# A change to a kernel

A Trainium2 kernel in Tile. Each change is traced through the code before it is run; then its result is given, and at the end why.

## The inputs

From the reference program:

~~~python
D_MODEL = 1024
BATCH = 1
SEQ = 1024
DEPTH = 1
CTX_LEN = 256
GRID_W = 64
D_MIX = D_MODEL
D_ATTN = D_MIX // 2
D_CONV = D_MIX - D_ATTN
HEAD_DIM = 64
N_Q_HEADS = D_ATTN // HEAD_DIM
N_KV_HEADS = 2
GROUP = N_Q_HEADS // N_KV_HEADS
ROPE_AXIS_DIM = HEAD_DIM // 2
ROPE_THETA = 10000.0
Q_BLOCK = 128
CONV_WIDTH = 31
CONV_PAD = (CONV_WIDTH - 1) // 2
EPS = 1e-6
Q_LO, Q_HI = 0, D_ATTN
K_LO, K_HI = Q_HI, Q_HI + N_KV_HEADS * HEAD_DIM
V_LO, V_HI = K_HI, K_HI + N_KV_HEADS * HEAD_DIM
ZA_LO, ZA_HI = V_HI, V_HI + D_ATTN
GLU_LO, GLU_HI = ZA_HI, ZA_HI + 2 * D_CONV
ZC_LO, ZC_HI = GLU_HI, GLU_HI + D_CONV
D_IN = ZC_HI
kernel_name = "hybrid_gqa_conformer_prefix_dit_layer"
_drawn_inputs = setup_inputs
def setup_inputs(seed: int = 0) -> dict:
    key = jax.random.key(seed)
    ks = jax.random.split(key, 20)
    nrm = jax.random.normal
    f32 = jnp.float32
    return {
        "x": nrm(ks[0], (BATCH, SEQ, D_MODEL), f32),
        "c": nrm(ks[1], (BATCH, D_MODEL), f32),
        "ctx": nrm(ks[2], (BATCH, CTX_LEN, D_MODEL), f32),
        "c_ctx": nrm(ks[3], (D_MODEL,), f32),
        "w_mod": nrm(ks[4], (DEPTH, D_MODEL, 3 * D_MODEL), f32) * D_MODEL ** -0.5,
        "b_mod": nrm(ks[5], (DEPTH, 3 * D_MODEL), f32) * 0.02,
        "norm_w": 1.0 + 0.05 * nrm(ks[6], (DEPTH, D_MODEL), f32),
        "w_in": nrm(ks[7], (DEPTH, D_MODEL, D_IN), f32) * D_MODEL ** -0.5,
        "q_norm_w": 1.0 + 0.05 * nrm(ks[8], (DEPTH, HEAD_DIM), f32),
        "k_norm_w": 1.0 + 0.05 * nrm(ks[9], (DEPTH, HEAD_DIM), f32),
        "conv_w": nrm(ks[10], (DEPTH, CONV_WIDTH, D_CONV), f32) * CONV_WIDTH ** -0.5,
        "conv_b": nrm(ks[11], (DEPTH, D_CONV), f32) * 0.02,
        "conv_ln_w": 1.0 + 0.05 * nrm(ks[12], (DEPTH, D_CONV), f32),
        "conv_ln_b": nrm(ks[13], (DEPTH, D_CONV), f32) * 0.02,
        "w_pw": nrm(ks[14], (DEPTH, D_CONV, D_CONV), f32) * D_CONV ** -0.5,
        "b_pw": nrm(ks[15], (DEPTH, D_CONV), f32) * 0.02,
        "w_out": nrm(ks[16], (DEPTH, D_MIX, D_MODEL), f32) * D_MIX ** -0.5,
    }
def setup_inputs(seed=0):
    import zlib
    import numpy as np
    out = dict(_drawn_inputs(seed))
    spreads = {}
    factors = {'ctx': 6.54,
     'b_mod': 3.93,
     'norm_w': 3.327,
     'q_norm_w': 8.0,
     'k_norm_w': 8.0,
     'conv_b': 8.0,
     'conv_ln_w': 4.802,
     'conv_ln_b': 8.0,
     'b_pw': 8.0}
    for name, (base, spread) in spreads.items():
        noise = np.random.default_rng([zlib.crc32(name.encode()), seed]).standard_normal(out[name].shape)
        drawn = base * np.exp(spread * noise) if base else spread * noise
        out[name] = __import__('jax').numpy.asarray(drawn.astype(out[name].dtype))
    for name, factor in factors.items():
        out[name] = (out[name] * factor).astype(out[name].dtype)
    return out
~~~

## The kernel

This version passes the check below. Parts that the changes do not touch are left out, as marked.

~~~python
from contextlib import ExitStack
import numpy as np
import concourse.bass as bass
import concourse.tile as tile
from concourse import mybir
from concourse.masks import make_identity
F32 = mybir.dt.float32
F32R = mybir.dt.float32r
BF16 = mybir.dt.bfloat16
AF = mybir.ActivationFunctionType
ALU = mybir.AluOpType
AX = mybir.AxisListType
PSUM = bass.MemoryType.PSUM
DRAM = bass.MemoryType.DRAM
P = 128
D = 1024
S = 1024
CTX = 256
NK = 8
DH = 64
KEYS = S + CTX
NKT = KEYS // P
CW = 31
PAD = (CW - 1) // 2
EPS = 1e-6
Q0, K0, ZA0, A0, G0, ZC0 = 0, 512, 768, 1280, 1792, 2304
ORDER = {
    "qa00": 0.0, "qb00": 1.04, "ma00": 2.04, "mb00": 2.2, "mc00": 2.74, "ex00": 3.76, "qa01": 3.85, "qb01": 4.53,
    "ma01": 4.67, "qa10": 4.92, "mb01": 5.68, "mc01": 5.74, "ex01": 6.68, "ma10": 7.84, "qb10": 7.85, "tr00": 9.04,
    "hi00": 9.12, "mb10": 9.25, "mc10": 9.58, "qa11": 10.61, "tr01": 10.82, "lo00": 11.28, "ex10": 11.29,
    "ra01": 11.91, "ma11": 11.95, "qb11": 12.11, "mb11": 12.21, "tr02": 12.52, "ra02": 12.61, "tr03": 12.72,
    "mc11": 12.89, "ex11": 13.94, "tr04": 14.13, "hi01": 14.29, "ra03": 15.32, "hi02": 15.33, "rz0": 15.73,
    "lo01": 16.12, "hi04": 16.52, "tr10": 16.57, "lo04": 16.94, "hi10": 17.07, "lo10": 17.18, "tr11": 17.88,
    "tr12": 18.15, "lo02": 18.2, "ra11": 18.85, "ra12": 19.38, "hi11": 19.67, "tr13": 19.76, "pv00": 19.87,
    "hi12": 19.92, "pv01": 19.97, "gs0": 19.98, "tr14": 20.25, "hi03": 20.45, "ra13": 20.56, "lo03": 21.12,
    "hi14": 22.35, "lo14": 23.44, "pv02": 23.58, "pv03": 24.18, "lo11": 25.13, "pv04": 25.21, "ol0": 25.34,
    "lo12": 25.5, "ad0": 26.34, "hi13": 26.94, "pv10": 27.39, "pv11": 27.57, "lo13": 28.72, "rz1": 29.84,
    "pv12": 30.43, "pv13": 30.65, "gs1": 30.74, "pv14": 31.13, "ol1": 32.16, "gt": 32.99, "ad1": 33.15, "mu": 33.33,
    "mh": 35.48, "ml": 36.74,
}
PERIOD = 13.4
ORDER0 = "qa00"
QTAG = {1: "acc", 2: "t", 3: "acc"}
QP = (-2.0, -1.99), (3.9, 3.91), (7.09, 7.19)
QN = 1.32, 7.57, 8.5
QS = 6.0, 11.0, 13.45
QT = 4.0
TAP, AHEAD = 1.33, 3.0
NPT = 0, 5, 5, 5
MODE = "DRRRD"
TAIL = 15 * PERIOD
CLOSE = 14
LN = 21.19, 23.45, 23.51, 27.61, 30.37, 30.38
SILU = 24.23
FIN = [], [(0, 0)], [(0, 1)], [(0, 2), (0, 3), (0, 4)]
OA = 23.31, 25.5, 31.35
WP = 8
MODF = 3
TLO = ['dp', 'pp', 'pp', 'dd', 'dd', 'dd', 'pd', 'dd']
START = (
    "L0 X0 L1 Q0 C0 W0 X1 Q1 L2 D0 Q2 R2 R0 L3 L4 Q3 R3 S0 | R1 C1 P00 P10 U00 W1 Q5 D1 M00 Q6 Q7 Q4 U10 R5 R4 R6 "
    "P20 R7 C2 M10 T3 P01 P11 V D2 U01 M01 P21 U11 C3 L5 M11 T4 D3 U20 C4 T5 U21 M21 M20 D4 L6 P30 U30 M30 C5 S1 "
    "P31 D5 T6 U31 L7 M31 P40 P50 U40 P41 M40 U41 C6 T7 D6 U50 M41 C7 P60 P51 D7 U51 U60 M50 P61 U61 M60 M51 P70 "
    "U70 P71 M61 U71 M70 M71"
)
class Layer:
    def __init__(self, ctx, tc, a):
        self.tc, self.nc, self.a = tc, tc.nc, a
        pool = lambda name, **kw: ctx.enter_context(tc.tile_pool(name=name, **kw))
        self.cst = pool("cst", bufs=1)
        self.big = pool("big", bufs=34)
        self.e5 = pool("e5", bufs=4)
        self.wk = pool("wk", bufs=8)
        self.sm = pool("sm", bufs=6)
        self.dram = pool("dram", bufs=1, space=DRAM)
        self.conv_queue, self.tap_queue = [], []
        self.t_pe = self.t_dve = 0.0
    def b4(self, shape, name, dt=F32):
        return self.big.tile(shape, dt, tag="b", name=name)
    def w2(self, shape, name, dt=F32):
        return self.wk.tile(shape, dt, tag="w", name=name)
    def small(self, shape, name, tag, bufs=4):
        return self.sm.tile(shape, F32, tag=tag, name=name, bufs=bufs)
    def bank(self, tag, name, dt=F32):
        raise NotImplementedError
    def split(self, hi, lo, src, hi_on="act", lo_on="dve"):
        nc = self.nc
        if hi_on == "act":
            nc.scalar.activation(hi, src, AF.Copy)
        else:
            nc.vector.tensor_copy(out=hi, in_=src)
        eng = nc.gpsimd if lo_on[0] == "p" else nc.vector
        eng.tensor_sub(out=lo, in0=src, in1=hi.bitcast(F32))
    def rstd(self, out, ss, scale):
        nc = self.nc
        n = out.shape[1]
        nc.vector.tensor_scalar(out=out, in0=ss, scalar1=scale, scalar2=EPS, op0=ALU.mult, op1=ALU.add)
        nc.gpsimd.tensor_tensor(out=out, in0=out, in1=self.mhalf[:, 0:n], op=ALU.pow)
    def pace(self, pe, dve):
        self.t_pe += pe
        for _ in range(round(pe / 5)):
            if self.tap_queue:
                self.tap_queue.pop(0)[1]()
        while self.conv_queue and self.t_dve + TAP <= self.t_pe + AHEAD:
            self.conv_queue.pop(0)()
            self.t_dve += TAP
        self.t_dve = max(self.t_dve, self.t_pe) + dve
    def setup(self):
        nc, a, cst = self.nc, self.a, self.cst
        row = lambda ap, n: ap.rearrange("o (r f) -> (o r) f", f=P)[0:n]
        crow = self.w2([16, P], "crow")
        brow = self.w2([24, P], "brow")
        nc.sync.dma_start(out=crow[0:8], in_=row(a["c"], 8))
        nc.scalar.dma_start(out=crow[8:16], in_=a["c_ctx"].rearrange("(r f) -> r f", f=P))
        nc.scalar.dma_start(out=brow[0:16], in_=row(a["b_mod"], 16))
        nc.scalar.dma_start(out=brow[16:24], in_=row(a["norm_w"], 8))
        self.ident = ident = cst.tile([P, P], F32, name="ident")
        make_identity(nc, ident)
        self.identr = cst.tile([P, P], F32R, name="identr")
        nc.vector.tensor_copy(out=self.identr, in_=ident)
        self.mhalf = cst.tile([P, 16], F32, name="mhalf")
        nc.gpsimd.memset(self.mhalf, -0.5)
        self.ones = cst.tile([P, P], F32, name="ones")
        nc.gpsimd.memset(self.ones, 1.0)
        pc = self.bank("t", "pc")
        nc.tensor.transpose(out=pc[:, 0:16], in_=crow, identity=ident[0:16, 0:16])
        self.sc = sc = cst.tile([P, 16], F32, name="sc")
        nc.scalar.activation(sc, pc[:, 0:16], AF.Silu)
        self.chl = chl = cst.tile([P, NK, 4], F32R, name="chl")
        cv = chl.rearrange("p k (s w) -> p w s k", w=2)
        scv = sc.rearrange("p (s k) -> p s k", s=2)
        nc.vector.tensor_copy(out=cv[:, 0], in_=scv)
        nc.vector.tensor_sub(out=cv[:, 1], in0=scv, in1=cv[:, 0].bitcast(F32))
        pb = self.bank("t", "pb")
        nc.tensor.transpose(out=pb[:, 0:24], in_=brow, identity=ident[0:24, 0:24])
        self.bcol = bcol = cst.tile([P, 24], F32, name="bcol")
        nc.vector.tensor_copy(out=bcol[:, 0:8], in_=pb[:, 0:8])
        nc.vector.tensor_scalar(out=bcol[:, 8:16], in0=pb[:, 8:16], scalar1=1.0, scalar2=None, op0=ALU.add)
        nc.vector.tensor_copy(out=bcol[:, 16:24], in_=pb[:, 16:24])
        self.modc = cst.tile([P, NK, 4], F32, name="modc")
    def vectors(self):
        nc, a, cst = self.nc, self.a, self.cst
        row = lambda ap, n: ap.rearrange("o (r f) -> (o r) f", f=P)[0:n]
        vrow = self.w2([16, P], "vrow")
        cwrow = self.w2([CW, 512], "cwrow")
        for i, n in enumerate(("conv_b", "conv_ln_w", "conv_ln_b", "b_pw")):
            nc.sync.dma_start(out=vrow[4 * i:4 * i + 4], in_=row(a[n], 4))
        nc.sync.dma_start(out=cwrow, in_=a["conv_w"].rearrange("o w c -> (o w) c"))
        pw = self.bank("t", "pcw")
        for b in range(4):
            nc.tensor.transpose(out=pw[:, b * 32:b * 32 + CW], in_=cwrow[:, b * P:(b + 1) * P],
                                identity=self.ident[0:CW, 0:CW])
        nc.tensor.transpose(out=pw[:, 128:144], in_=vrow, identity=self.ident[0:16, 0:16])
        self.cw = cst.tile([P, 4, 32], F32, name="cw")
        nc.vector.tensor_copy(out=self.cw[:, :, 0:CW],
                              in_=pw[:, 0:128].rearrange("p (b w) -> p b w", w=32)[:, :, 0:CW])
        self.vcol = cst.tile([P, 16], F32, name="vcol")
        nc.vector.tensor_copy(out=self.vcol, in_=pw[:, 128:144])
    def tables(self):
        nc, a, cst = self.nc, self.a, self.cst
        wq = cst.tile([P, DH], F32, name="wq")
        self.wkn = wk = cst.tile([P, DH], F32, name="wkn")
        nc.sync.dma_start(out=wq, in_=a["q_norm_w"].partition_broadcast(P))
        nc.sync.dma_start(out=wk, in_=a["k_norm_w"].partition_broadcast(P))
        cs = self.b4([P, 2, 8, DH], "cs")
        nc.sync.dma_start(out=cs, in_=a["rope"].rearrange("s (t p) d -> p s t d", p=P))
        nc.vector.tensor_scalar(out=wq, in0=wq, scalar1=1.0 / 8.0, scalar2=None, op0=ALU.mult)
        self.tq = self.b4([P, 2, 8, DH], "tq")
        self.tk = self.b4([P, 2, 8, DH], "tk")
        for t, w in ((self.tk, wk), (self.tq, wq)):
            nc.gpsimd.tensor_mul(out=t.rearrange("p s t d -> p (s t) d"), in0=cs.rearrange("p s t d -> p (s t) d"),
                                 in1=w.unsqueeze(1).broadcast_to([P, 16, DH]))
    def w_stage(self, src, cols, name, h):
        st = self.b4([P, 4, 256], f"{name}s{h}")
        o = 0
        for c0, w in cols:
            self.nc.sync.dma_start(out=st[:, :, o:o + w],
                                   in_=src[h * 512:(h + 1) * 512, c0:c0 + w].rearrange("(k p) n -> p k n", p=P))
            o += w
        return st
    def w_split(self, st, name, shape=(P, 4, 256), **on):
        hi = self.b4(list(shape), f"{name}h", F32R)
        lo = self.b4(list(shape), f"{name}l", F32R)
        self.split(hi, lo, st, **on)
        return hi, lo
    def load_w(self, src, cols, name, **on):
        hl = []
        for h in range(2):
            st = self.w_stage(src, cols, name, h)
            hl.append(self.w_split(st, f"{name}{h}", **on))
        return [x[0] for x in hl], [x[1] for x in hl]
    def mod_load(self, j):
        nc = self.nc
        wm = self.a["w_mod"][0]
        cols = [(j * P, P), (D + j * P, P)]
        if j >= MODF:
            self.wms[j] = [self.w_stage(wm, cols, f"wm{j}", h) for h in range(2)]
            return
        self.wms[j] = []
        for h in range(2):
            st = self.e5.tile([P, 4, 256], F32, tag="e", name=f"wm{j}{h}")
# ... lines 202 to 205 left out
    def mod_split(self, j):
        hl = [self.w_split(st, f"wm{j}{h}", lo_on=TLO[j][h]) for h, st in enumerate(self.wms[j])]
        self.wms[j] = [x[0] for x in hl], [x[1] for x in hl]
    def mod_mm(self, j):
        nc = self.nc
        parts = j >= MODF
        n = 4 if parts else 2
        self.rows = rows = self.bank("m", f"mrow{j}")
        ws = self.wms.pop(j)
        scv = self.sc.rearrange("p (s k) -> p s k", s=2)
        for k in range(NK):
            for i, w in enumerate(ws if parts else (ws,)):
                nc.tensor.matmul(rows[0:n, 0:256], lhsT=self.chl[:, k, :] if parts else scv[:, :, k],
                                 rhs=w[k // 4][:, k % 4, :], start=k == 0 and i == 0,
                                 stop=k == NK - 1 and (i == 1 or not parts))
    def mod_cols(self, j):
# ... lines 222 to 230 left out
        if parts:
            mt = self.small([P, 4], f"mt{j}", "mt", 2)
            nc.vector.tensor_reduce(out=mt, in_=mc[:, 0:8].rearrange("p (a w) -> p a w", w=2), axis=AX.X, op=ALU.add)
        else:
            mt = mc
# ... lines 236 to 238 left out
        nc.vector.tensor_scalar(out=self.modc[:, j, 2:4], in0=mt[:, 2:4], scalar1=c[:, 8 + j:9 + j],
                                scalar2=c[:, 16 + j:17 + j], op0=ALU.add, op1=ALU.mult)
    def gate(self):
        nc, a = self.nc, self.a
        acc = self.b4([P, D], "gacc")
        ws = []
        def load(k):
            ws.append(self.b4([P, D], f"wg{k}"))
            nc.sync.dma_start(out=ws[k], in_=a["w_mod"][0, k * P:(k + 1) * P, 2 * D:3 * D])
        def add(k):
            if k == 0:
                nc.vector.tensor_scalar(out=acc, in0=ws[k], scalar1=self.sc[:, 0:1], scalar2=None, op0=ALU.mult)
            else:
                nc.vector.scalar_tensor_tensor(out=acc, in0=ws[k], scalar=self.sc[:, k:k + 1], in1=acc, op0=ALU.mult,
                                               op1=ALU.add)
        def total():
            self.gb = self.b4([P, D], "gb")
            nc.sync.dma_start(out=self.gb, in_=a["b_mod"][:, 2 * D:3 * D].partition_broadcast(P))
            for h in range(2):
                ps = self.bank("t", f"gps{h}")
                sl = slice(h * 512, (h + 1) * 512)
                nc.tensor.matmul(ps, lhsT=self.ones, rhs=acc[:, sl], start=True, stop=True)
                nc.vector.tensor_add(out=self.gb[:, sl], in0=ps, in1=self.gb[:, sl])
        return [lambda k=k: (load(k), add(k)) for k in range(NK)] + [total]
    def load_tokens(self, src, n, name):
        xs = []
        for t in range(n):
            x = self.b4([P, D], f"{name}{t}")
            self.nc.sync.dma_start(out=x, in_=src[t * P:(t + 1) * P, :])
            xs.append(x)
        return xs
    def norm_stats(self, x):
        junk = self.wk.tile([P, D], BF16, tag="w", name="junk")
        ss = self.small([P, 1], "ss", "ss")
        self.nc.scalar.activation(junk, x, AF.Square, accum_out=ss)
        r = self.small([P, 1], "rs", "rs")
        self.rstd(r, ss, 1.0 / D)
        return r
    def norm_tokens(self, xs):
        for x in xs:
            r = self.norm_stats(x)
            self.nc.vector.tensor_scalar(out=x, in0=x, scalar1=r, scalar2=None, op0=ALU.mult)
        return xs
    def turn_x(self, j, h):
        self.tp[j, h] = tp = self.bank("t", f"xt{j}{h}")
        for i in range(4):
            self.nc.tensor.transpose(out=tp[:, i * P:(i + 1) * P], in_=self.xs[h * 4 + i][:, j * P:(j + 1) * P],
                                     identity=self.ident)
    def make_u(self, j, h):
        if h == 0:
            self.uh.append(self.b4([P, S], f"uh{j}", F32R))
            self.ul.append(self.b4([P, S], f"ul{j}", F32R))
        u = self.w2([P, 512], f"u{j}{h}")
        self.nc.scalar.activation(u, self.tp[j, h], AF.Identity, bias=self.modc[:, j, 0:1], scale=self.modc[:, j, 2:3])
        sl = slice(h * 512, (h + 1) * 512)
        self.split(self.uh[j][:, sl], self.ul[j][:, sl], u, hi_on="dve", lo_on=("dve", "pool")[h])
    def make_uctx(self):
# ... lines 296 to 298 left out
        for h in range(2):
            hi = self.b4([P, 4, CTX], f"uch{h}", F32R)
            lo = self.b4([P, 4, CTX], f"ucl{h}", F32R)
            for jj in range(2):
                tp = self.bank("t", f"ct{h}{jj}")
                u = self.w2([P, 2, CTX], f"uc{h}{jj}")
                for i in range(2):
# ... lines 306 to 309 left out
                    nc.scalar.activation(u[:, i], tp[:, i * CTX:(i + 1) * CTX], AF.Identity,
                                         bias=self.modc[:, j, 1:2], scale=self.modc[:, j, 3:4])
                sl = slice(jj * 2, jj * 2 + 2)
                self.split(hi[:, sl], lo[:, sl], u, hi_on="dve")
            self.ch.append(hi)
            self.cl.append(lo)
    def mm_T(self, acc, w, c, k, first, last, halves=(0, 1)):
        nc = self.nc
        hs, ls = w
        wh, wl = hs[k // 4][:, k % 4, c:c + P], ls[k // 4][:, k % 4, c:c + P]
        steps = [(wh, self.uh), (wh, self.ul), (wl, self.uh)]
        for i, (ww, uu) in enumerate(steps):
            for h in halves:
                nc.tensor.matmul(acc[h], lhsT=ww, rhs=uu[k][:, h * 512:(h + 1) * 512],
                                 start=first and i == 0, stop=last and i == 2)
    def proj_T(self, w, c, name):
        acc = [self.bank("acc", f"{name}{h}") for h in range(2)]
        for k in range(NK):
            self.mm_T(acc, w, c, k, k == 0, k == NK - 1)
        return acc
    def proj_tok(self, w, g, name, ctx=False, tag="acc"):
        acc = self.bank(tag, name)
        for t in range(2):
            self.mm_tok(acc, w, g, t, ctx)
        return acc.rearrange("p (t n) -> p t n", t=2)
    def mm_tok(self, acc, w, g, t, ctx=False):
        hs, ls = w
        for k in range(NK):
            if ctx:
                uh, ul = (u[k // 4][:, k % 4, t * P:(t + 1) * P] for u in (self.ch, self.cl))
            else:
                sl = slice((2 * g + t) * P, (2 * g + t + 1) * P)
                uh, ul = self.uh[k][:, sl], self.ul[k][:, sl]
            wh, wl = hs[k // 4][:, k % 4, :], ls[k // 4][:, k % 4, :]
            for i, (x, y) in enumerate(((uh, wh), (uh, wl), (ul, wh))):
                self.nc.tensor.matmul(acc[:, t * 256:(t + 1) * 256], lhsT=x, rhs=y, start=k == 0 and i == 0,
                                      stop=k == NK - 1 and i == 2)
    def glu(self, b, pa, pg):
        nc = self.nc
        up = self.e5.tile([P, S + 2 * PAD], F32, tag="e", name=f"up{b}")
# ... lines 350 to 355 left out
        st = {}
        npt = NPT[b]
        cw, bias = self.cw[:, b], self.vcol[:, b:1 + b]
        def tap2(w):
            if w == CW - npt:
                st["y2"] = self.b4([P, S], f"yz{b}")
            for o in (0, 512):
                y2 = st["y2"][:, o:o + 512]
                if w == CW - npt:
                    nc.scalar.activation(y2, up[:, w + o:w + o + 512], AF.Identity, scale=cw[:, w:w + 1], bias=bias)
                else:
                    t = self.w2([P, 512], f"ct{b}{w}{o}")
                    nc.scalar.activation(t, up[:, w + o:w + o + 512], AF.Copy, scale=cw[:, w:w + 1])
                    nc.gpsimd.tensor_add(out=y2, in0=y2, in1=t)
        def tap(w):
            if w == 0:
                while self.tap_queue and self.tap_queue[0][0] == b:
                    self.tap_queue.pop(0)[1]()
                st["y"] = self.py.tile([P, S], F32, tag="y", name=f"yp{b}") if b < 3 else self.b4([P, S], f"y{b}")
# ... lines 375 to 378 left out
            if w == 0 and npt == 0:
                nc.vector.tensor_scalar(out=y, in0=up[:, 0:S], scalar1=cw[:, 0:1], scalar2=bias, op0=ALU.mult,
                                        op1=ALU.add)
            else:
                nc.vector.scalar_tensor_tensor(out=out, in0=up[:, w:w + S], scalar=cw[:, w:w + 1],
                                               in1=y if w else st["y2"], op0=ALU.mult, op1=ALU.add)
            if last:
                self.y.append(out)
        for w in range(CW - npt, CW):
            self.tap_queue.append((b, lambda w=w: tap2(w)))
        for w in range(CW - npt):
            self.conv_queue.append(lambda w=w: tap(w))
    def silu_zc(self, b, acc):
        nc = self.nc
        z = self.b4([P, S], f"zc{b}")
        for h in range(2):
            nc.scalar.activation(z[:, h * 512:(h + 1) * 512], acc[h], AF.Silu)
        nc.sync.dma_start(out=self.zc_d[:, b, :], in_=z)
    def ln_stats(self, g, t):
        nc = self.nc
        if t == 0:
            self.ns[g] = self.e5.tile([P, 2, 512], F32, tag="e", name=f"n{g}")
        tp = self.bank("t", f"yt{g}{t}")
        for b in range(4):
            nc.tensor.transpose(out=tp[:, b * P:(b + 1) * P],
                                in_=self.y[b][:, (2 * g + t) * P:(2 * g + t + 1) * P], identity=self.ident)
        n = self.ns[g][:, t]
        nc.scalar.activation(n, tp, AF.Copy)
        st = self.small([P, 6], "bst", "bst")
        nc.vector.bn_stats(out=st, in_=n)
        self.mv[g, t] = mv = self.small([P, 3], "bmv", "bmv")
        nc.vector.bn_aggr(out=mv[:, 0:2], in_=st)
        self.rstd(mv[:, 2:3], mv[:, 1:2], 1.0)
    def ln_norm(self, g):
        for t in range(2):
            n, mv = self.ns[g][:, t], self.mv[g, t]
            self.nc.vector.tensor_scalar(out=n, in0=n, scalar1=mv[:, 0:1], scalar2=mv[:, 2:3], op0=ALU.subtract,
                                         op1=ALU.mult)
    def ln_swish(self, g):
        nc = self.nc
        self.zcr[g] = self.b4([P, 4, 256], f"zcr{g}")
        nc.sync.dma_start(out=self.zcr[g], in_=self.zc_d[:, :, g * 256:(g + 1) * 256])
        sh = self.b4([P, 4, 256], f"sh{g}", F32R)
        sl = self.b4([P, 4, 256], f"sl{g}", F32R)
        for bb in range(2):
            tp = self.bank("t", f"nt{g}{bb}")
            s = self.w2([P, 2, 256], f"s{g}{bb}")
            for i in range(2):
                b = 2 * bb + i
                for t in range(2):
                    nc.tensor.transpose(out=tp[:, i * 256 + t * P:i * 256 + (t + 1) * P],
                                        in_=self.ns[g][:, t, b * P:(b + 1) * P], identity=self.ident)
                nc.scalar.activation(s[:, i], tp[:, i * 256:(i + 1) * 256], AF.Silu,
                                     bias=self.vcol[:, 8 + b:9 + b], scale=self.vcol[:, 4 + b:5 + b])
            self.split(sh[:, 2 * bb:2 * bb + 2], sl[:, 2 * bb:2 * bb + 2], s)
        self.s[g] = sh, sl
    def pointwise(self, g, wp):
        nc = self.nc
        sh, sl = self.s[g]
        hi = self.b4([P, 4, 256], f"mch{g}", F32R)
        lo = self.b4([P, 4, 256], f"mcl{g}", F32R)
        for ob in range(2):
            acc = self.pw_bank(g, ob)
            m = self.w2([P, 2, 256], f"m{g}{ob}")
            hi_w, lo_w = wp[ob]
            for i in range(2):
                o = acc[:, i * 256:(i + 1) * 256]
                for kb in range(4):
                    wh, wl = hi_w[:, kb, i * P:(i + 1) * P], lo_w[:, kb, i * P:(i + 1) * P]
                    for q, (x, y) in enumerate(((wh, sh), (wh, sl), (wl, sh))):
                        nc.tensor.matmul(o, lhsT=x, rhs=y[:, kb, :], start=kb == 0 and q == 0,
                                         stop=kb == 3 and q == 2)
                b = 2 * ob + i
                nc.vector.scalar_tensor_tensor(out=m[:, i], in0=o, scalar=self.vcol[:, 12 + b:13 + b],
                                               in1=self.zcr[g][:, b], op0=ALU.add, op1=ALU.mult)
            self.split(hi[:, 2 * ob:2 * ob + 2], lo[:, 2 * ob:2 * ob + 2], m)
        self.mc[g] = hi, lo
    def norm_rope(self, ps, nh, g, table, name):
        nc = self.nc
        n = 2 * nh
        w = n * DH
        pv = ps.rearrange("p t (h d) -> p t h d", d=DH)
        sq = self.w2([P, 2, nh, DH], f"{name}sq")
        nc.scalar.activation(sq, pv, AF.Square)
        ss = self.small([P, 16], "qss", "qss")[:, 0:n]
        nc.vector.tensor_reduce(out=ss, in_=sq.rearrange("p t h d -> p (t h) d"), axis=AX.X, op=ALU.add)
        r = self.small([P, 16], "qr", "qr")[:, 0:n]
        self.rstd(r, ss, 1.0 / DH)
        out = self.w2([P, n, DH], f"{name}o")
        if table is None:
            for t in range(2):
                nc.vector.tensor_mul(out=out[:, t * nh:(t + 1) * nh], in0=pv[:, t],
                                     in1=self.wkn.unsqueeze(1).broadcast_to([P, nh, DH]))
        else:
            t1 = self.w2([P, 2, nh, DH], f"{name}t1")
            t2 = self.w2([P, 2, nh, DH], f"{name}t2")
            for i, t in enumerate((t1, t2)):
                nc.vector.tensor_mul(out=t, in0=pv, in1=table[:, i, 2 * g:2 * g + 2, :].unsqueeze(2)
                                     .broadcast_to([P, 2, nh, DH]))
            ov, v1, v2 = (x.rearrange(s, s=2, e=16) for x, s in (
                (out, "p h (x s e) -> p s (h x) e"), (t1, "p t h (x s e) -> p s (t h x) e"),
                (t2, "p t h (x s e) -> p s (t h x) e")))
            for s in range(2):
                nc.gpsimd.tensor_add(out=ov[:, s], in0=v1[:, s], in1=v2[:, 1 - s])
        nc.gpsimd.tensor_mul(out=out, in0=out, in1=r.unsqueeze(2).broadcast_to([P, n, DH]))
        return out
    def kv(self, g, ps, ctx=False):
        nc = self.nc
        kt0 = 2 * g
        vs = ps[:, :, 128:256].rearrange("p t (h d) -> p t h d", d=DH)
        vd = self.v[:, kt0:kt0 + 2]
        nc.scalar.activation(vd[:, :, :, 0, :], vs, AF.Copy)
        nc.vector.tensor_sub(out=vd[:, :, :, 1, :], in0=vs, in1=vd[:, :, :, 0, :].bitcast(F32))
        k = self.norm_rope(ps[:, :, 0:128], 2, g, None if ctx else self.tk, f"k{g}")
        kd = self.b4([P, 4, 2, 2, DH], f"kd{g}", F32R)
        kb = k.unsqueeze(2).broadcast_to([P, 4, 2, DH])
        nc.scalar.activation(kd[:, :, 0], kb, AF.Copy)
        nc.vector.tensor_sub(out=kd[:, :, 1], in0=kb, in1=kd[:, :, 0].bitcast(F32))
        for kvh in range(2):
            tp = self.bank("t", f"kt{g}{kvh}", F32R)
            for w in range(2):
                for t in range(2):
                    nc.tensor.transpose(out=tp[:, w * 256 + t * P:w * 256 + (t + 1) * P],
                                        in_=kd[:, 2 * t + kvh, w].rearrange("p s d -> p (s d)"),
                                        identity=self.identr)
            nc.scalar.activation(self.kT[kvh][:, :, kt0 * P:(kt0 + 2) * P],
                                 tp.bitcast(F32).rearrange("p (w n) -> p w n", w=2), AF.Copy)
    def q(self, c, g, ps):
        return self.norm_rope(ps, 4, g, self.tq, f"q{c}{g}")
    def q_split(self, c, g, x):
        hl = self.b4([P, 8, 2, DH], f"hl{c}{g}", F32R)
        self.split(hl[:, :, 0], hl[:, :, 1], x)
        return hl
    def q_turn(self, c, g, hl, hp):
        nc = self.nc
        if hp == 0:
            self.qT[c].append(self.b4([P, 4, 256], f"qT{c}{g}", F32R))
        tp = self.bank("t", f"qt{c}{g}{hp}", F32R)
        for i in range(2):
            for t in range(2):
                nc.tensor.transpose(out=tp[:, i * 256 + t * P:i * 256 + (t + 1) * P],
                                    in_=hl[:, 4 * t + 2 * hp + i].rearrange("p s d -> p (s d)"),
                                    identity=self.identr)
        nc.scalar.activation(self.qT[c][g][:, 2 * hp:2 * hp + 2], tp.bitcast(F32).rearrange("p (w n) -> p w n", w=2),
                             AF.Copy)
    def silu_za(self, c, gp, accs):
        nc = self.nc
        z = self.b4([P, 4, 256], f"za{c}{gp}")
        for i, acc in enumerate(accs):
            nc.scalar.activation(z[:, 2 * i:2 * i + 2], acc, AF.Silu)
        nc.sync.dma_start(out=self.za_d[:, 4 * gp:4 * gp + 4, c * 256:(c + 1) * 256], in_=z)
    def op_q(self, u, t, part):
        nc, st = self.nc, self.st[u]
        g, h = u
        qt, kT = self.qT[h // 4][g], self.kT[h // 4]
        s0 = t * KEYS
        own = ((0, 512), (512, 512)) if t == 0 else ((256, 512), (768, 512))
        shared = ((1024, 256),) if t == 0 else ((0, 256),)
        before = [self.s_use[t], self.s_use[1 - t]] if part else [self.s_use[t]]
        for k0, n in shared if part else own:
            for w in range(2):
                mm = nc.tensor.matmul(self.s5[:, s0 + k0:s0 + k0 + n], lhsT=qt[:, h % 4, t * P:(t + 1) * P],
                                      rhs=kT[:, w, k0:k0 + n], start=w == 0, stop=w == 1)
                self.s_deps("PE", mm, [x for x in before if x])
        st["q", t, part] = mm.ins
    def s_deps(self, eng, ins, needs):
        tc = self.tc
        for x in needs:
            tc.add_manual_dep(ins.ins, x.name, self.sync_dep, reason="banks of s5")
        for e in ("PE", "DVE", "ACT"):
            if e != eng:
                tc.declare_no_dep(ins.ins, group="s5" + e, keep=needs, reason="other banks of s5")
        tc.add_to_no_dep_group("s5" + eng, ins.ins)
    def op_ma(self, u, t):
        st = self.st[u]
        st["nm", t] = nm = self.small([P, 3], "nm", "nm")
        r = self.nc.vector.reduce_max(out=nm[:, 0:1], in_=self.s5[:, 1536 * t:1536 * t + 1024], axis=AX.X, negate=True)
        self.s_deps("DVE", r, [st["q", t, 0]])
    def op_mb(self, u, t):
        st = self.st[u]
        r = self.nc.vector.reduce_max(out=st["nm", t][:, 1:2], in_=self.s5[:, 1024 + 256 * t:1280 + 256 * t],
                                      axis=AX.X, negate=True)
        self.s_deps("DVE", r, [st["q", t, 1]])
    def op_mc(self, u, t):
        nm = self.st[u]["nm", t]
        self.nc.vector.tensor_tensor(out=nm[:, 2:3], in0=nm[:, 0:1], in1=nm[:, 1:2], op=ALU.min)
    def op_ex(self, u, t):
        nc, st = self.nc, self.st[u]
        if "z" not in st:
            st["z"] = self.small([P, 2], "z", "z")
        st["e", t] = e = self.e5.tile([P, KEYS], F32, tag="e", name=f"e{u[0]}{u[1]}{t}")
        ex = nc.scalar.activation(e, self.s5[:, t * KEYS:(t + 1) * KEYS], AF.Exp, bias=st["nm", t][:, 2:3],
                                  accum_out=st["z"][:, t:t + 1])
        self.s_deps("ACT", ex, [st["q", t, 0], st["q", t, 1]])
        self.s_use[t] = ex.ins
    def op_tr(self, u, k):
        nc, st = self.nc, self.st[u]
        st["T", k] = tp = self.bank("t", f"pt{u[0]}{u[1]}{k}")
        for i in range(2):
            for t in range(2):
                nc.tensor.transpose(out=tp[:, i * 256 + t * P:i * 256 + (t + 1) * P],
                                    in_=st["e", t][:, (2 * k + i) * P:(2 * k + i + 1) * P], identity=self.ident)
    def op_ra(self, u, k):
        if MODE[k] == "D":
            return
        st = self.st[u]
        st["p", k] = self.b4([P, 2, 512], f"p{u[0]}{u[1]}{k}", F32R)
        st["raw", k] = raw = self.w2([P, 512], f"raw{u[0]}{u[1]}{k}")
        self.nc.scalar.activation(raw, st["T", k], AF.Copy)
        st["T", k] = raw
    def op_hi(self, u, k):
        nc, st = self.nc, self.st[u]
        if MODE[k] == "D":
            st["p", k] = p = self.b4([P, 2, 512], f"p{u[0]}{u[1]}{k}", F32R)
            nc.scalar.activation(p[:, 0], st["T", k], AF.Copy)
        else:
            nc.vector.tensor_copy(out=st["p", k][:, 0], in_=st["T", k])
    def op_lo(self, u, k):
        nc, st = self.nc, self.st[u]
        eng = nc.vector if MODE[k] == "D" else nc.gpsimd
        p = st["p", k]
        eng.tensor_sub(out=p[:, 1], in0=st["T", k], in1=p[:, 0].bitcast(F32))
    def op_pv(self, u, k):
        nc, st = self.nc, self.st[u]
        if k == 0:
            st["pv"] = self.pv_bank(u)
        for i in range(2):
            kt = 2 * k + i
            for j in range(2):
                nc.tensor.matmul(st["pv"][:, 0:256], lhsT=self.v[:, kt, u[1] // 4].rearrange("p w d -> p (w d)"),
                                 rhs=st["p", k][:, j, i * 256:(i + 1) * 256], start=kt == 0 and j == 0,
                                 stop=kt == 9 and j == 1)
    def op_rz(self, u):
        st = self.st[u]
        st["rz"] = self.small([P, 2], "rz", "rz")
        self.nc.vector.reciprocal(out=st["rz"], in_=st["z"])
    def op_gs(self, u):
        nc, st = self.nc, self.st[u]
        g, h = u
        if h % 2 == 0:
            self.gs = self.w2([P, 2, P], f"gs{g}{h}")
        st["gs"] = self.gs
        c = (h % 2) * DH
        nc.gpsimd.tensor_mul(out=self.gs[:, :, c:c + DH], in0=self.zas[g][:, :, h * DH:(h + 1) * DH],
                             in1=st["rz"].unsqueeze(2).broadcast_to([P, 2, DH]))
    def op_ol(self, u):
        nc, st = self.nc, self.st[u]
        rows = slice((u[1] % 2) * DH, (u[1] % 2 + 1) * DH)
        st["ol"] = self.w2([P, 256], f"ol{u[0]}{u[1]}")
        nc.scalar.activation(st["ol"][rows], st["pv"][DH:P, 0:256], AF.Copy)
    def op_ad(self, u):
        nc, st = self.nc, self.st[u]
        rows = slice((u[1] % 2) * DH, (u[1] % 2 + 1) * DH)
        if u[1] % 2 == 0:
            self.mm = self.w2([P, 256], f"mm{u[0]}{u[1]}")
        st["mm"] = self.mm
        nc.vector.tensor_add(out=self.mm[rows], in0=st["pv"][0:DH, 0:256], in1=st["ol"][rows])
    def op_gt(self, u):
        nc, st = self.nc, self.st[u]
        st["gt"] = tp = self.bank("t", f"gt{u[0]}{u[1]}")
        for t in range(2):
            nc.tensor.transpose(out=tp[:, t * P:(t + 1) * P], in_=st["gs"][:, t], identity=self.ident)
    def op_mu(self, u):
        st = self.st[u]
        st["m"] = self.w2([P, 256], f"ma{u[0]}{u[1]}")
        self.nc.vector.tensor_mul(out=st["m"], in0=st["gt"][:, 0:256], in1=st["mm"])
    def op_mh(self, u):
        g, h = u
        if h == 1:
            self.ma.append((self.b4([P, 4, 256], f"mah{g}", F32R), self.b4([P, 4, 256], f"mal{g}", F32R)))
        self.nc.scalar.activation(self.ma[g][0][:, h // 2], self.st[u]["m"], AF.Copy)
    def op_ml(self, u):
        g, h = u
        self.nc.gpsimd.tensor_sub(out=self.ma[g][1][:, h // 2], in0=self.st[u]["m"],
                                  in1=self.ma[g][0][:, h // 2].bitcast(F32))
    def attention(self, hooks):
        tc = self.tc
        units = [(g, h) for g in range(4) for h in range(8)]
        self.st = {u: {} for u in units}
        self.zas = []
        order = [(off + PERIOD * p, p, op) for op, off in ORDER.items() for p in range(len(units) // 2)]
        order += [(t, -1 - i, fn) for i, (t, fn) in enumerate(hooks)]
        with tc.manual_schedule():
            for _, p, op in sorted(order, key=lambda x: x[:2]):
                if p < 0:
                    op()
                    continue
                if op == ORDER0:
                    if p % 4 == 0:
                        g = p // 4
                        self.zas.append(self.b4([P, 2, 512], f"zar{g}"))
                        self.nc.sync.dma_start(out=self.zas[g], in_=self.za_d[:, 2 * g:2 * g + 2, :])
                name, args = op[:2], [int(x) for x in op[2:]]
                if name in ("gt", "mu", "mh", "ml"):
                    args = [1]
                u = units[2 * p + args[0]]
                if name in ("qa", "qb"):
                    self.op_q(u, args[1], int(name == "qb"))
                else:
                    getattr(self, "op_" + name)(u, *args[1:])
        self.st = {}
    def out_w(self, n, i, **on):
        return self.w_split(self.out_stage(n, i), f"wo{n}{i}", [P, 2, 512], **on)
    def out_stage(self, n, i):
        st = self.b4([P, 2, 512], f"wo{n}{i}s")
        self.nc.sync.dma_start(out=st, in_=self.a["w_out"][0, i * 256:(i + 1) * 256, n * 512:(n + 1) * 512]
                               .rearrange("(k p) n -> p k n", p=P))
        return st
    def out_mm(self, n, t, w, half):
        if half == 0:
            self.oacc[n, t] = self.bank("acc", f"o{n}{t}")
        mh, ml = (self.mc if half else self.ma)[t // 2]
        o = self.oacc[n, t]
        sl = slice(t % 2 * P, (t % 2 + 1) * P)
        for k in range(4):
            h, l = mh[:, k, sl], ml[:, k, sl]
            wh, wl = (x[:, k % 2, :] for x in w[2 * half + k // 2])
            for i, (p, q) in enumerate(((h, wh), (h, wl), (l, wh))):
                self.nc.tensor.matmul(o, lhsT=p, rhs=q, start=half == k == i == 0,
                                      stop=half == 1 and k == 3 and i == 2)
    def out_store(self, n, t):
        nc, a = self.nc, self.a
        c0 = n * 512
        if t % 2 == 0:
            self.xr[n] = self.b4([P, 2, 512], f"xr{n}{t}")
            nc.sync.dma_start(out=self.xr[n], in_=a["x"][0, t * P:(t + 2) * P, c0:c0 + 512].rearrange(
                "(t p) n -> p t n", p=P))
        r = self.w2([P, 512], f"r{n}{t}")
        for o0, o1 in [(0, 256), (256, 512)] if (n, t) == (1, 7) else [(0, 512)]:
            nc.vector.tensor_mul(out=r[:, o0:o1], in0=self.oacc[n, t][:, o0:o1], in1=self.gb[:, c0 + o0:c0 + o1])
            nc.vector.tensor_add(out=r[:, o0:o1], in0=r[:, o0:o1], in1=self.xr[n][:, t % 2, o0:o1])
            nc.sync.dma_start(out=a["out"][0, t * P:(t + 1) * P, c0 + o0:c0 + o1], in_=r[:, o0:o1])
    def run(self):
        tc, a = self.tc, self.a
        w_in, w_out, w_pw = a["w_in"][0], a["w_out"][0], a["w_pw"][0]
        self.uh, self.ul, self.y, self.ma, self.mc = [], [], [], [], {}
        self.qT = [[], []]
        self.zcr, self.ns, self.mv, self.s, self.oacc, self.xr = {}, {}, {}, {}, {}, {}
        self.zc_d = self.dram.tile([P, 4, S], F32, name="zc_d")
        self.za_d = self.dram.tile([P, 8, 512], F32, name="za_d")
        self.kT = [self.cst.tile([P, 2, KEYS], F32R, name=f"kT{i}") for i in range(2)]
        self.v = self.cst.tile([P, NKT, 2, 2, DH], F32R, name="v")
        psum = lambda name, bufs: tc.tile_pool(name=name, bufs=bufs, space=PSUM)
        with ExitStack() as ctx:
            pt = ctx.enter_context(psum("pt", 2))
            pools = {"t": pt}
            self.bank = lambda tag, name, dt=F32: pools[tag].tile([P, 512], dt, tag=tag, name=name)
            with psum("pa", 4) as pools["acc"]:
                with psum("pm", 2) as pools["m"]:
                    w = self.start(w_in)
                with psum("py", 1) as self.py:
                    wq, hl = self.project(w, w_in)
            pools["acc"] = pv = ctx.enter_context(psum("pv", 1))
            with ExitStack() as att:
                ps = att.enter_context(psum("ps", 1))
                self.s5 = ps.tile([P, 2 * KEYS], F32, tag="s5", name="s5")
                self.pv_bank = lambda u: pv.tile([P, 512], F32, tag="acc", name=f"pv{u[0]}{u[1]}")
                self.s_use = [None, None]
                self.sync_dep = mybir.DependencyInfo(mybir.DependencyClass.Sync, mybir.DependencyReason.DATA)
# ... lines 738 to 740 left out
                def proj(g, t):
                    if t == 0:
                        acc[g] = self.bank(QTAG[g], f"q1{g}")
                    self.mm_tok(acc[g], wq, g, t)
# ... lines 745 to 754 left out
                def stage(n):
                    if n[1] == "o":
                        st[n] = self.out_stage(0, src[n])
                    else:
                        st[n] = self.w_stage(w_pw, [(src[n], 256)], n, 0)
                    wt[n] = [self.b4(list(st[n].shape), f"{n}{x}", F32R) for x in "hl"]
                def split(n, h):
                    hi, lo, x = (x.rearrange("p a b -> p (a b)")[:, 512 * h:512 * h + 512] for x in (*wt[n], st[n]))
                    self.split(hi, lo, x, hi_on="dve")
# ... lines 764 to 768 left out
                def tail_pools():
                    att.close()
                    pools["acc"] = ctx.enter_context(psum("po", 4))
                    pw = ctx.enter_context(psum("pw", 1))
                    self.pw_bank = lambda g, ob: (pw, pv)[ob].tile([P, 512], F32, tag="acc", name=f"pw{g}{ob}")
                    nw.extend([wt["wo0"], wt["wo1"]])
# ... lines 775 to 779 left out
                for f, t in zip(steps, LN):
                    add(TAIL + t, f)
                add(TAIL + SILU, lambda: self.nc.scalar.activation(self.small([P, 1], "sj", "sj"), self.ones[:, 0:1],
                                                                   AF.Silu))
                for g, t in enumerate(OA):
# ... lines 785 to 787 left out
            def finish(n, t):
                done.append((n, t))
                if n or t >= len(OA):
                    self.out_mm(n, t, ws[n], 0)
                self.out_mm(n, t, ws[n], 1)
                self.out_store(n, t)
# ... lines 794 to 809 left out
    GLU = staticmethod(lambda b: [(A0 + b * P, P), (G0 + b * P, P)])
    def start(self, w_in):
        self.setup()
        x, wcol = self.a["x"][0], self.GLU(0)
        self.wms, self.xs, self.tp, st, w, r = {}, [None] * 8, {}, {}, ([], []), {}
        pa = [self.bank("acc", f"a0{h}") for h in range(2)]
        pg = [self.bank("acc", f"g0{h}") for h in range(2)]
        def tokens(h):
            self.xs[4 * h:4 * h + 4] = self.load_tokens(x[h * 512:(h + 1) * 512], 4, f"x{h}")
        def split(h):
            for part, t in zip(w, self.w_split(st[h], f"wglu0{h}")):
                part.append(t)
        def mm(j, h):
            self.mm_T(pg, w, P, j, j == 0, j == NK - 1, (h,))
            self.mm_T(pa, w, 0, j, j == 0, j == NK - 1, (h,))
        def scale(i):
            self.nc.vector.tensor_scalar(out=self.xs[i], in0=self.xs[i], scalar1=r.pop(i), scalar2=None, op0=ALU.mult)
        steps = {"L": self.mod_load, "X": tokens, "W": lambda h: st.update({h: self.w_stage(w_in, wcol, "wglu0", h)}),
                 "S": split, "T": self.mod_split, "C": self.mod_mm, "D": self.mod_cols,
# ... lines 829 to 890 left out
def rope_const():
    t = np.arange(S)
    freqs = (np.float32(10000.0) ** (-np.arange(0, 32, 2, dtype=np.float32) / np.float32(32))).astype(np.float32)
    ar = (t // 64).astype(np.float32)[:, None] * freqs[None, :]
    ac = (t % 64).astype(np.float32)[:, None] * freqs[None, :]
    cos = np.concatenate([np.cos(ar), np.cos(ar), np.cos(ac), np.cos(ac)], axis=1)
    sin = np.concatenate([np.sin(ar), -np.sin(ar), np.sin(ac), -np.sin(ac)], axis=1)
    return np.ascontiguousarray(np.stack([cos, sin]).astype(np.float32))
_INS = ["x", "c", "ctx", "c_ctx", "w_mod", "b_mod", "norm_w", "w_in", "q_norm_w", "k_norm_w", "conv_w", "conv_b",
        "conv_ln_w", "conv_ln_b", "w_pw", "b_pw", "w_out"]
def build(tc, aps):
    with ExitStack() as ctx:
        Layer(ctx, tc, aps).run()
def kernel(**inputs):
# ... lines 905 to 910 left out
    for n, v in host.items():
        arrays[f"in_{n}"] = v
        aps[n] = nc.dram_tensor(f"in_{n}", v.shape, mybir.dt.from_np(v.dtype), kind="ExternalInput").ap()
    aps["out"] = nc.dram_tensor("out_0", (1, S, D), F32, kind="ExternalOutput").ap()
    with tile.TileContext(nc, schedule_with_timeline_sim=True) as tc:
        build(tc, aps)
    nc.finalize()
# ... lines 918 to 920 left out
~~~

## The check

Each version is built for the chip and then run in the instruction-level simulator with its race detector on. The run must end, and the outputs must be finite and agree with the reference within bounds. A version can fail by a data race, a semaphore race, a deadlock, NaN or inf, wrong values, a read of memory that it has not written, or a refusal by the build. The simulator fills memory that was never written with NaN and refuses most reads of bytes that still belong to an earlier tile. Tile gives a tile its slot at its first write; tiles of one tag take their slots in the order in which the code first writes them, while other ready work may be reordered; a deadlock over slots is found when the kernel is built. The race detector takes semaphore waits and drains, with what follows from them, as order. Queue order serves between TensorE's matmuls and transposes, except in the row-tile case below; on another engine it does not order a compute instruction's write after an earlier compute instruction's read, whatever the distance. It also counts as data races, when nothing orders them, two engines on one PSUM bank and 32-partition quadrant, reads included; two matmuls from different row tiles of one tiling mode into one bank and quadrant; and two Pool instructions in which different Q7 cores both read or both write the same 16 partitions, the cores being counted from each operand's start partition. A wait on an engine's compute instruction covers its earlier compute instructions. Most reads of SBUF or PSUM bytes last written under another tensor's name are refused, padding included.

## Change 1, to the kernel above

~~~diff
--- before.py
+++ after.py
@@ -25,11 +25,11 @@
 EPS = 1e-6
 Q0, K0, ZA0, A0, G0, ZC0 = 0, 512, 768, 1280, 1792, 2304
 ORDER = {
-    "qa00": 0.0, "qb00": 1.04, "ma00": 2.04, "mb00": 2.2, "mc00": 2.74, "ex00": 3.76, "qa01": 3.85, "qb01": 4.53,
-    "ma01": 4.67, "qa10": 4.92, "mb01": 5.68, "mc01": 5.74, "ex01": 6.68, "ma10": 7.84, "qb10": 7.85, "tr00": 9.04,
-    "hi00": 9.12, "mb10": 9.25, "mc10": 9.58, "qa11": 10.61, "tr01": 10.82, "lo00": 11.28, "ex10": 11.29,
+    "qa00": 0.0, "qb00": 1.04, "ma00": 2.04, "mb00": 2.2, "ex00": 3.76, "qa01": 3.85, "qb01": 4.53,
+    "ma01": 4.67, "qa10": 4.92, "mb01": 5.68, "ex01": 6.68, "ma10": 7.84, "qb10": 7.85, "tr00": 9.04,
+    "hi00": 9.12, "mb10": 9.25, "qa11": 10.61, "tr01": 10.82, "lo00": 11.28, "ex10": 11.29,
     "ra01": 11.91, "ma11": 11.95, "qb11": 12.11, "mb11": 12.21, "tr02": 12.52, "ra02": 12.61, "tr03": 12.72,
-    "mc11": 12.89, "ex11": 13.94, "tr04": 14.13, "hi01": 14.29, "ra03": 15.32, "hi02": 15.33, "rz0": 15.73,
+    "ex11": 13.94, "tr04": 14.13, "hi01": 14.29, "ra03": 15.32, "hi02": 15.33, "rz0": 15.73,
     "lo01": 16.12, "hi04": 16.52, "tr10": 16.57, "lo04": 16.94, "hi10": 17.07, "lo10": 17.18, "tr11": 17.88,
     "tr12": 18.15, "lo02": 18.2, "ra11": 18.85, "ra12": 19.38, "hi11": 19.67, "tr13": 19.76, "pv00": 19.87,
     "hi12": 19.92, "pv01": 19.97, "gs0": 19.98, "tr14": 20.25, "hi03": 20.45, "ra13": 20.56, "lo03": 21.12,
@@ -551,25 +551,25 @@
         tc.add_to_no_dep_group("s5" + eng, ins.ins)
     def op_ma(self, u, t):
         st = self.st[u]
-        st["nm", t] = nm = self.small([P, 3], "nm", "nm")
+        st["nm", t] = nm = self.small([P, 2], "nm", "nm")
         r = self.nc.vector.reduce_max(out=nm[:, 0:1], in_=self.s5[:, 1536 * t:1536 * t + 1024], axis=AX.X, negate=True)
         self.s_deps("DVE", r, [st["q", t, 0]])
     def op_mb(self, u, t):
         st = self.st[u]
-        r = self.nc.vector.reduce_max(out=st["nm", t][:, 1:2], in_=self.s5[:, 1024 + 256 * t:1280 + 256 * t],
-                                      axis=AX.X, negate=True)
+        nm = st["nm", t]
+        junk = self.sm.tile([P, 256], BF16, tag="mj", name="mj", bufs=2)
+        r = self.nc.vector.tensor_scalar(out=junk, in0=self.s5[:, 1024 + 256 * t:1280 + 256 * t], scalar1=-1.0,
+                                         scalar2=nm[:, 0:1], op0=ALU.mult, op1=ALU.min, accum_out=nm[:, 1:2])
         self.s_deps("DVE", r, [st["q", t, 1]])
-    def op_mc(self, u, t):
-        nm = self.st[u]["nm", t]
-        self.nc.vector.tensor_tensor(out=nm[:, 2:3], in0=nm[:, 0:1], in1=nm[:, 1:2], op=ALU.min)
+        st["mb", t] = r.ins
     def op_ex(self, u, t):
         nc, st = self.nc, self.st[u]
         if "z" not in st:
             st["z"] = self.small([P, 2], "z", "z")
         st["e", t] = e = self.e5.tile([P, KEYS], F32, tag="e", name=f"e{u[0]}{u[1]}{t}")
-        ex = nc.scalar.activation(e, self.s5[:, t * KEYS:(t + 1) * KEYS], AF.Exp, bias=st["nm", t][:, 2:3],
+        ex = nc.scalar.activation(e, self.s5[:, t * KEYS:(t + 1) * KEYS], AF.Exp, bias=st["nm", t][:, 1:2],
                                   accum_out=st["z"][:, t:t + 1])
-        self.s_deps("ACT", ex, [st["q", t, 0], st["q", t, 1]])
+        self.s_deps("ACT", ex, [st["q", t, 0], st["q", t, 1], st["mb", t]])
         self.s_use[t] = ex.ins
     def op_tr(self, u, k):
         nc, st = self.nc, self.st[u]
~~~

### Trace

1. The diff, hunk by hunk.
 - `ORDER`: the four keys `mc00`, `mc01`, `mc10`, `mc11` go; every other offset stays.
 - `op_ma`: the `nm` tile shrinks from [P, 3] to [P, 2], same tag, 4 slots.
 - `op_mb`: `reduce_max` on s5 becomes `tensor_scalar` with mult by -1.0, min with `nm[:, 0:1]`, `accum_out=nm[:, 1:2]`, and an output to a new BF16 tile [P, 256], tag "mj", 2 slots in `sm`.
 - `op_mc` is removed; `st["mb", t] = r.ins` is added.
 - `op_ex`: the bias moves from column 2 to column 1, and `st["mb", t]` joins the needs of `s_deps`.

2. Dispatch after the removal. `attention` builds `name, args = op[:2], ...` and calls `"op_" + name`. All four `mc` keys are gone from `ORDER`, so no call reaches the missing method. For each (head, t), `ma` comes before `mb` and `mb` before `ex`: 2.04, 2.2, 3.76; 4.67, 5.68, 6.68; 7.84, 9.25, 11.29; 11.95, 12.21, 13.94. `st["mb", t]` therefore exists when `op_ex` reads it. No key error arises.

3. Coverage of the maximum. For t = 0, `ma` reads columns 0..1023 and `mb` 1024..1279, which together are what `ex` reads, 0..1279. For t = 1, `ma` reads 1536..2559, `mb` 1280..1535, and `ex` 1280..2559. `ma` writes min(-s) over its 1024 keys into column 0. In `mb`, each element becomes -s, and op1=min brings in column 0. Is the accumulator a min or a sum? The printed call names no separate reduction, so op1=min is the natural one, either as the fold over the elements or as a fold seeded with scalar2; both readings give min(column 0, min over 256 of -s), the old column 2. An add would give a hugely negative bias and zero sums in `z`. The Trainium skill does not say which op the accumulator of `tensor_scalar` takes, so this remains a residual doubt. Small rounding of the bias would be harmless, because `e` and its sum `z` use the same bias.

4. Legality of the new instruction. The source is one PSUM tensor in fp32. The Trainium skill's PSUM page allows VectorE at most one tensor input from PSUM and excludes pointer scalars from that count; `nm[:, 0:1]` is a [P, 1] fp32 pointer in SBUF anyway. The immediate -1.0 is fp32. The output goes to SBUF, so the 4-byte PSUM write rule does not apply. `accum_out` is fp32 and the operation is min, so bf16 rounding of `junk` does not accumulate; the existing `norm_stats` likewise pairs a BF16 junk with a fp32 `accum_out`, though on ScalarE. Output [P, 256] matches input [P, 256].

5. RAW from `ma` to `mb` on `nm[:, 0:1]`. The VectorE page of the Trainium skill warns that a [P, 1] statistic used by the next op as its pointer scalar is stale without a wait. Does `s_deps` strip that dependency? It loops over `("PE", "DVE", "ACT")` with `if e != eng`, so for eng "DVE" only the groups s5PE and s5ACT are declared free. `ma` is in s5DVE, and its edge to `mb` through `nm` is left for Tile to synchronize. That one closes on `if e != eng`.

6. RAW from `mb` to `ex` on `nm[:, 1:2]`. Here the hazard is real in kind: `ex` declares no dependency on group s5DVE, and `mb` belongs to it. Formerly the edge ran through `mc`, which was in no group. Now the needs list holds `st["mb", t]`, so it gets `add_manual_dep(..., self.sync_dep)`, and it is also in `keep=needs`. The dependency class is Sync, so a semaphore wait on completion is drawn. `ma` is an earlier instruction of the same engine, so that wait covers it too.

7. Bank conflicts, s5 spanning 5 banks. t = 0 reads banks 0, 1 and the first half of 2; t = 1 the second half of 2 and banks 3, 4. Could `mb01` read bank 2 during `ex00`? `mb01` waits for `qb01`, whose `before` is `[s_use[1], s_use[0]]`; `ex00` at 3.76 set `s_use[0]` before `qb01` at 4.53. `mb10` waits for `qb10` (7.85), which waits for `ex01` (6.68). `mb11` waits for `qb11` (12.11), behind `ex10` (11.29). In the next pair `qb00` at 14.44 follows `ex11` at 13.94. `ex` itself follows its own `mb` by step 6. `ma01` uses banks 3, 4 while `ex00` uses 0 to 2. The later matmuls wait for `ex`, hence transitively for `ma` and `mb`. Every bank is ordered.

8. Slots. `nm` is still first written by `ma`, with the order unchanged over 4 slots; its last reader is still `ex`. The slot of the fifth `nm` is the first one's, and its `ma` follows `qa` on the same t, which waits for the previous `ex` of that t, itself after the first one's `ex`. "mj" has DVE as its only writer and no reader, so its release waits only on earlier DVE work; two slots cannot form a cycle. WAW on `junk` is a tracked same-engine dependency of a new tile, not in a declared-free group.

9. Space, in bytes per partition. `cst`: ident, identr, ones, cw at 512 each give 2048; mhalf, sc, vcol 192; chl, modc 256; bcol 96; wq, wkn 512; kT 20480; v 10240; together 33824. `big` 34 × 4096 = 139264. `e5` 4 × 5120 = 20480. `wk` 8 × 2048 = 16384. The small tags, padded to 32 bytes: ss, rs, bst, bmv, nm, z, rz, sj 128 each = 1024, qss and qr 512, mt 64; together 1600. Sum 211552; "mj" adds 2 × 512 = 1024, giving 212576. The usable space is about 212800, so about 200 bytes remain. Tiles in left-out lines, if any, are not counted; it fits narrowly on what is printed.

10. Unwritten bytes. Column 0 is written by `ma`, column 1 by the accumulator, both under this tile; column 2 no longer exists and nobody reads it. `junk` is never read.

11. Weighing. No certain fault was found. The riskiest new access is `ex` reading `nm[:, 1:2]` straight from a grouped DVE instruction; `[st["q", t, 0], st["q", t, 1], st["mb", t]]` closes it. Remaining doubts are the accumulator's operation and a tight space total. The forecast is a pass.

Verdict before the run: it passes the check (chance of passing: 77 in 100).

### Result

The version passed the check. It also gave the right result on a Trainium2 chip.

## Why change 1 passed

A near version read memory that it had not written, or went out of bounds:

~~~text
RuntimeError: Attempt to read data for sbuf tensor nm_2974 (id: 360) accessed memory that's uninitialized
~~~

From that version to this one:

~~~diff
--- before.py
+++ after.py
@@ -562,4 +562,5 @@
                                          scalar2=nm[:, 0:1], op0=ALU.mult, op1=ALU.min, accum_out=nm[:, 1:2])
         self.s_deps("DVE", r, [st["q", t, 1]])
+        st["mb", t] = r.ins
     def op_ex(self, u, t):
         nc, st = self.nc, self.st[u]
@@ -569,5 +570,5 @@
         ex = nc.scalar.activation(e, self.s5[:, t * KEYS:(t + 1) * KEYS], AF.Exp, bias=st["nm", t][:, 1:2],
                                   accum_out=st["z"][:, t:t + 1])
-        self.s_deps("ACT", ex, [st["q", t, 0], st["q", t, 1]])
+        self.s_deps("ACT", ex, [st["q", t, 0], st["q", t, 1], st["mb", t]])
         self.s_use[t] = ex.ins
     def op_tr(self, u, k):
~~~

The easiest place to break is the bias that `op_ex` reads. In the starting kernel it came from `op_mc`, which called no `s_deps` and so stood in no group, and Tile kept its edge to the activation. Now `nm[:, 1:2]` is written by the `tensor_scalar` of `op_mb`, which `tc.add_to_no_dep_group("s5" + eng, ins.ins)` puts in `s5DVE`. On the ACT side, `s_deps` calls `declare_no_dep` against `s5DVE` except for `keep=needs`.

So the `nm` edge survives only because `st["mb", t] = r.ins` is in the needs list: `add_manual_dep` draws a Sync edge and `keep` exempts it. The wait also covers `op_ma`, and orders both DVE reads of s5 before the activation and the later matmuls.

The near version lacks exactly those two pieces. Its message, a read of uninitialized memory in `nm_2974`, is most likely the activation reading column 1 before `op_mb` wrote it; the message names the tensor, not the instruction pair. The deciding rule comes from the code: an exemption by group also drops a true dependency through another tile. The message bears it out.

The trace in hindsight. The forecast was right, and step 6 decided it: it found `mb` in `s5DVE` and closed the risk by the new needs entry, which is what the near version lacks. Recounted: the printed tiles come to 211552 bytes, 212576 with "mj", leaving about 200 of about 212800; the bank ranges and offsets also agree. Step 3 rested on a guess about the accumulator's operation and step 9 on tiles in left-out lines. The pass settles that the build accepts the operands and the space. The simulator and chip runs settle that the accumulated value serves correctly as the bias on these inputs.

To carry over. When an instruction inside a declared no-dependency group becomes the producer of a value that an exempted instruction reads, check that it is named in the kept list or that another wait orders the two. An ungrouped instruction that used to stand between them may have carried the order.
